# A change to a kernel

A Trainium2 kernel in raw Bass. Each change is traced through the code before it is run; then its result is given, and at the end why.

## The inputs

From the reference program:

~~~python
D_MODEL = 1024
BATCH = 1
SEQ = 256
DEPTH = 2
RMS_EPS = 1e-6
CHUNK = 128
A_HEADS = 4
A_HEAD_DIM = D_MODEL // 8
A_WIDTH = A_HEADS * A_HEAD_DIM
B_GROUP = 16
B_WIDTH = D_MODEL // 2
B_GROUPS = B_WIDTH // B_GROUP
B_STATE = 64
DT_MIN = 1e-3
DT_MAX = 1e-1
AB_IN = 2 * A_WIDTH + B_WIDTH
AB_OUT = A_WIDTH + B_WIDTH
C_HEADS = 8
QK_NOPE = 128
QK_ROPE = 64
V_HEAD = 128
Q_LORA = 384
KV_LORA = 256
C_IN = Q_LORA + KV_LORA + QK_ROPE
ROPE_THETA = 10000.0
Q_BLOCK = 128
D_FF = 2816
N_EXPERTS = 8
TOP_K = 2
D_FF_EXPERT = 3584
MOE_BLOCK = 128
kernel_name = "hybrid_sgu_s5_mla_moe_encoder"
~~~

The reference program's inputs, by name, type and shape:

~~~text
x: float32 [1, 256, 1024]
c: float32 [1, 1024]
ada_w: float32 [2, 1024, 6144]
ada_b: float32 [2, 6144]
norm_mix_g: float32 [2, 1024]
norm_ffn_g: float32 [2, 1024]
final_g: float32 [1024]
ab_w_in: float32 [1, 1024, 1536]
sgu_v_g: float32 [1, 4, 128]
sgu_w_s: float32 [1, 4, 128, 128]
sgu_b_s: float32 [1, 4, 128]
s5_lam_re: float32 [1, 2, 32, 64]
s5_lam_im: float32 [1, 2, 32, 64]
s5_log_dt: float32 [1, 2, 32]
s5_b_re: float32 [1, 2, 32, 64, 16]
s5_b_im: float32 [1, 2, 32, 64, 16]
s5_c_re: float32 [1, 2, 32, 16, 64]
s5_c_im: float32 [1, 2, 32, 16, 64]
s5_d: float32 [1, 512]
s5_w_glu: float32 [1, 512, 512]
ab_w_out: float32 [1, 1024, 1024]
ffn_w1: float32 [1, 1024, 2816]
ffn_w3: float32 [1, 1024, 2816]
ffn_w2: float32 [1, 2816, 1024]
mla_w_in: float32 [1, 1024, 704]
mla_q_norm_g: float32 [1, 384]
mla_kv_norm_g: float32 [1, 256]
mla_w_uq: float32 [1, 384, 1536]
mla_w_ukv: float32 [1, 256, 2048]
mla_w_o: float32 [1, 1024, 1024]
moe_w_router: float32 [1, 1024, 8]
moe_w1: float32 [1, 8, 1024, 3584]
moe_w3: float32 [1, 8, 1024, 3584]
moe_w2: float32 [1, 8, 3584, 1024]
~~~

## The kernel

This version passes the check below. Parts that the changes do not touch are left out, as marked.

~~~python
import concourse.bass as bass
from concourse import mybir
from contextlib import ExitStack
F32 = mybir.dt.float32
I32 = mybir.dt.int32
ALU = mybir.AluOpType
ACT = mybir.ActivationFunctionType
AX = mybir.AxisListType
P = 128
D, T = 1024, 256
KD, TT = D // P, T // P
EPS = 1e-6
HEADS_A = 4
STATE, GROUPS = 64, 32
QUADS = 4
S5_TILES = 32
BATCHES = S5_TILES // 2
F_DENSE = 2816 // P
HEADS, QT, KVT = 8, 3, 2
SCALE = (128 + 64) ** -0.5
E_N = 8
F_CHUNKS = 3584 // 512
SPILL = 3
BLOCKS = E_N + SPILL
SLOTS, ITEM = 7, 4096
TWO_PI = 6.283185307179586
ROUND = 12582912.0
ROUND12 = 3072.0
OFF = 4096.0
SIZES = ([8 * 512] * 4 + [8 * 512] * 3 + [8 * 512] * 20 + [4 * 512] + [8 * 512] * 2
# ... lines 31 to 33 left out
I_MOE = 55
MOE_ITEMS = 3 * F_CHUNKS
COLS = {}
def _cols(table, spec):
    at = 0
    for name, n in spec:
        table[name] = (at, at + n)
        at += n
    return at
N_KEEP = _cols(COLS, [("c", 8), ("ada_b", 96), ("g_mix", 16), ("g_ffn", 16), ("g_fin", 8), ("g_sgu", 4),
                      ("d_skip", 4), ("g_q", 3), ("g_kv", 2), ("half_pi", 1), ("ident", P), ("step", 8), ("down", 8)])
COLS_A = {}
N_A = _cols(COLS_A, [("b_re", 8 * P), ("b_im", 8 * P), ("c_re", S5_TILES * 32), ("c_im", S5_TILES * 32),
                     ("lam_re", 32), ("lam_im", 32), ("log_dt", 32), ("w_s", 512), ("b_s", 512), ("iota", T)])
COLS_C = {}
N_C = _cols(COLS_C, [("cos", T), ("sin", T), ("rot", P)])
COLS_D = {}
N_D = _cols(COLS_D, [("router", 64), ("iota_s", P), ("tri", P)])
def trunk(nc, x_in, keep_in, a_in, c_in, d_in, pre_in, moe_in, out, upto=4):
    ctx = ExitStack()
    with ctx:
        def sb(name, shape, dt=F32):
            return ctx.enter_context(nc.sbuf_tensor(name, shape, dt))
        def sem(name):
            return ctx.enter_context(nc.semaphore(name))
# ... lines 59 to 62 left out
        keep = sb("keep", [P, N_KEEP])
        ones = sb("ones", [P, P])
        cs = sb("cs", [P, KD])
        mod = sb("mod", [P, 96])
        gain = sb("gain", [P, 4, KD])
        var = sb("var", [P, T])
        rstd = sb("rstd", [P, T])
        ARENA = 17288
        arena = sb("arena", [P, ARENA])
        psum = ctx.enter_context(nc.psum_tensor("psum", [P, 8, 512], F32))
        bank = [psum[:, i, :] for i in range(8)]
        def kp(name):
            a, b = COLS[name]
            return keep[:, a:b]
        ident = kp("ident")
        class Phase:
            def __init__(self):
                self.at = 0
            def cut(self, *shape):
                n = 1
                for s in shape:
                    n *= s
                v = arena[:, self.at:self.at + n]
                self.at += n
                assert self.at <= ARENA, self.at
                if len(shape) == 2:
                    v = v.rearrange("p (a b) -> p a b", a=shape[0])
                if len(shape) == 3:
                    v = v.rearrange("p (a b c) -> p a b c", a=shape[0], b=shape[1])
                return v
        ph = Phase()
        pa = ph.cut(N_A)
        def ka(name):
            a, b = COLS_A[name]
            return pa[:, a:b]
        b_re = ka("b_re").rearrange("p (a b) -> p a b", a=8)
        b_im = ka("b_im").rearrange("p (a b) -> p a b", a=8)
        c_re = ka("c_re").rearrange("p (a b) -> p a b", a=32)
        c_im = ka("c_im").rearrange("p (a b) -> p a b", a=32)
        w_s = ka("w_s").rearrange("p (a b) -> p a b", a=4)
# ... lines 103 to 115 left out
        part = ph.cut(2, T)
        xre = ph.cut(2, 2, T)
        xim = ph.cut(2, 2, T)
        row = ph.cut(2, 512)
        mod_rows = [ph.cut(P), rstd[:, 0:P], rstd[:, P:2 * P]]
        ab = h
        t1, t2, zr, zi = (sq[:, 2 * i:2 * i + 2, :] for i in range(4))
        s_tmp = sq[:, 0:2, :]
        ph = Phase()
        silu_f = ph.cut(4, T)
        act_f = ph.cut(4, T)
        ph = Phase()
        pc = ph.cut(N_C)
# ... lines 129 to 144 left out
        ph = Phase()
        pd = ph.cut(N_D)
# ... lines 147 to 166 left out
        spill_int = ctx.enter_context(nc.sbuf_tensor("spill_int", [1, 8], I32))
# ... lines 168 to 170 left out
        act_own, dve_own, pool_own = sem("act_own"), sem("dve_own"), sem("pool_own")
        cs_ready, ones_ready = sem("cs_ready"), sem("ones_ready")
        sq_ready, ss_ready, var_ready, rstd_ready, xn_ready, h_act, h_dve = (
            sem(n) for n in ("sq_ready", "ss_ready", "var_ready", "rstd_ready", "xn_ready", "h_act", "h_dve"))
        row_ready, row_copied = sem("row_ready"), sem("row_copied")
        row_sent = [sem("row_sent0"), sem("row_sent1")]
        modc_ready, mod_ready = sem("modc_ready"), sem("mod_ready")
        uvb_ready, uvb_act = sem("uvb_ready"), sem("uvb_act")
        rev_ready = sem("rev_ready")
        vvar_ready, vstd_ready, v_ready = sem("vvar_ready"), sem("vstd_ready"), sem("v_ready")
# ... lines 181 to 183 left out
        vw_ready, vw_used, xs_ready, c_done, yq_ready, tab_used = (
            sem(n) for n in ("vw_ready", "vw_used", "xs_ready", "c_done", "yq_ready", "tab_used"))
# ... lines 186 to 200 left out
            sem(n) for n in ("eup", "esilu", "eact", "etr", "etr_copied", "ydone", "ye_act", "ye_dve", "sc_mm", "y_added"))
        moe_done = sem("moe_done")
        stored = sem("stored")
        modr = [sem("modrows_a"), sem("modrows_b"), sem("modrows_c")]
        block = ctx.enter_context(nc.Block())
        def ada_place(a):
            return (0, 4 * a) if a < 4 else (1, 4 * (a - 4)) if a < 12 else (2, 4 * (a - 12))
        SS_BANK = [2, 4, 0, 6, 0]
        N_NORM = {1: 1, 2: 2, 3: 3, 4: 4}[upto]
        def job_out(job):
            if job < 4:
                return qn[:, 2 * job:2 * job + 2, :]
            if job < 6:
                return qr[:, 2 * (job - 4):2 * (job - 4) + 2, :]
            if job < 10:
                return kn[:, 2 * (job - 6):2 * (job - 6) + 2, :]
            return vv[:, (job - 10) // 2, ((job - 10) % 2) * 512:((job - 10) % 2) * 512 + 512]
        def pick_at(b, i):
            flat = pick.rearrange("p a b c -> p (a b c)")
            return flat[:, bass.ds(b * (TT * P) + i * P, P)]
        def spread_at(b):
            flat = spread.rearrange("p a b -> p (a b)")
            return flat[:, bass.ds(b * T, T)]
        @block.sync
        def _(eng):
            eng.dma_start(keep[:, :], keep_in).then_inc(keep_s, 16)
            eng.dma_start(x[:, :, :], x_in).then_inc(x_in_s, 16)
            limit = [0, 30, 48, 55, 55][upto]
            for i in range(limit):
                if i >= SLOTS:
                    eng.wait_ge(items_used, i - SLOTS + 1)
                n = SIZES[i]
                eng.dma_start(ring[:, i % SLOTS, 0:n], pre_in[i, :, 0:n]).then_inc(item_in[i % SLOTS], 16)
                if i == 3:
                    eng.dma_start(pa, a_in).then_inc(pa_s, 16)
            if upto == 4:
                def expert_items(e, b):
                    for m in range(MOE_ITEMS):
                        i = I_MOE + m
                        eng.wait_ge(items_used, b * MOE_ITEMS + (i - SLOTS + 1))
                        eng.dma_start(ring[:, i % SLOTS, :], moe_in[e, m]).then_inc(item_in[i % SLOTS], 16)
                expert_items(0, 0)
                with eng.Fori(1, E_N) as b:
# ... lines 244 to 254 left out
        def _(eng):
            own = [0]
            def link(ins):
                own[0] += 1
                ins.then_inc(pool_own, 1)
                eng.wait_ge(pool_own, own[0])
            eng.wait_ge(pa_s, 16)
            eng.wait_ge(angle_ready, 1)
            for b in range(BATCHES):
                q, dr, jp = b // 4, (b // 2) % 2, b % 2
                tiles = [dr * 16 + q * 4 + 2 * jp + i for i in range(2)]
                for i, t in enumerate(tiles):
                    eng.tensor_scalar(part[:, i, :], iota_t, thi[:, t:t + 1], None, ALU.mult)
                    ins = eng.tensor_scalar(whole[:, i, :], iota_t, th[:, t:t + 1], ROUND, ALU.mult, ALU.add)
# ... lines 269 to 279 left out
            if upto >= 3:
                eng.wait_ge(x_updated, 2 * KD)
                eng.dma_start(pc, c_in).then_inc(pc_s, 16)
            if upto == 4:
                eng.wait_ge(x_updated, 3 * KD)
                eng.dma_start(pd, d_in).then_inc(pd_s, 16)
        @block.scalar
        def _(eng):
            own = [0]
            def link(ins):
                own[0] += 1
                ins.then_inc(act_own, 1)
                eng.wait_ge(act_own, own[0])
            def copy_row(a):
                eng.wait_ge(row_ready, a + 1)
                if a >= 2:
                    eng.wait_ge(row_sent[a % 2], 16 * (a // 2))
                eng.activation(row[0:1, a % 2, :], bank[a % 2][0:1, :], ACT.Copy).then_inc(row_copied, 1)
                eng.wait_ge(row_copied, a + 1)
                t, r = ada_place(a)
                eng.dma_start(mod_rows[t][r:r + 4, :], row[0:1, a % 2, :].rearrange("o (a b) -> o a b", a=4))\
                    .then_inc(row_sent[a % 2], 16)
            def norm(n, final=False):
                if n == 0:
                    eng.wait_ge(x_in_s, 16)
                else:
                    eng.wait_ge(x_updated, KD * n)
                eng.activation(sq[:, :, :], x[:, :, :], ACT.Square).then_inc(sq_ready, 1)
                if n == 0:
                    return
                norm_root(n)
                norm_apply(n, final)
            def norm_root(n):
                eng.wait_ge(var_ready, n + 1)
                eng.activation(rstd[:, :], var[:, :], ACT.Sqrt).then_inc(rstd_ready, 1)
            def norm_apply(n, final=False):
                if final:
                    return
                eng.wait_ge(xn_ready, n + 1)
                eng.wait_ge(mod_ready, 1 + (n > 0))
                sh = (n // 2) * 48 + (n % 2) * 24
                for k in range(0, KD, 2):
                    ins = eng.activation(h[:, k, :], sq[:, k, :], ACT.Identity, bias=mod[:, sh + k:sh + k + 1],
                                         scale=gain[:, n, k:k + 1])
                ins.then_inc(h_act, 1)
            eng.wait_ge(keep_s, 16)
            eng.activation(cs[:, :], kp("c"), ACT.Silu).then_inc(cs_ready, 1)
            norm(0)
            for a in range(4):
                copy_row(a)
            norm_root(0)
            eng.wait_ge(pa_s, 16)
            link(eng.activation(dt, ka("log_dt"), ACT.Exp))
            eng.wait_ge(sc1_ready, 1)
            eng.activation(mag, tmp_a, ACT.Exp).then_inc(exps_ready, 1)
            eng.wait_ge(angle_ready, 1)
            eng.activation(s1, th, ACT.Sin, scale=TWO_PI)
            link(eng.activation(tmp_b, th, ACT.Abs))
            eng.activation(c1, tmp_b, ACT.Sin, bias=kp("half_pi"), scale=-TWO_PI).then_inc(exps_ready, 1)
            norm_apply(0)
            for i in range(2):
                eng.wait_ge(uvb_ready, i + 1)
                eng.activation(ua[:, 2 * i:2 * i + 2, :], bank[2 + i][:, :].rearrange("p (a b) -> p a b", a=2),
# ... lines 343 to 346 left out
            for i in range(2):
                eng.wait_ge(uvb_ready, i + 5)
                eng.activation(ub[:, 2 * i:2 * i + 2, :], bank[6 + i][:, :].rearrange("p (a b) -> p a b", a=2),
                               ACT.Copy).then_inc(uvb_act, 1)
            eng.wait_ge(vvar_ready, 1)
            eng.activation(vstat, vstat, ACT.Sqrt).then_inc(vstd_ready, 1)
            def tables(b):
                eng.wait_ge(turn_ready, b + 1)
                if b >= 2:
                    eng.wait_ge(tab_used, b - 1)
                link(eng.activation(tab_s[:, b % 2], turn[:, b % 2], ACT.Sin, scale=TWO_PI))
                link(eng.activation(turn[:, b % 2], turn[:, b % 2], ACT.Abs))
                eng.activation(tab_c[:, b % 2], turn[:, b % 2], ACT.Sin, bias=kp("half_pi"), scale=-TWO_PI)\
                    .then_inc(tab_ready, 1)
            tables(0)
            tables(1)
            a = 4
            for b in range(BATCHES):
                for _ in range(2 if b < 4 else 1):
                    copy_row(a)
                    a += 1
                if b + 2 < BATCHES:
                    tables(b + 2)
            eng.wait_ge(yq_ready, QUADS)
# ... lines 371 to 376 left out
            if upto >= 2:
                for f in range(F_DENSE):
                    eng.wait_ge(up_ready, f + 1)
                    if f >= 4:
                        eng.wait_ge(actf_ready, f - 3)
                    eng.activation(silu_f[:, f % 4, :], bank[f % 4][:, 0:T], ACT.Silu).then_inc(silu_ready, 1)
                norm(2, upto == 2)
            if upto >= 3:
                for i in range(3):
                    eng.wait_ge(z_ready, i + 1)
                    eng.activation(z[:, 2 * i:2 * i + 2, :], bank[1 + i][:, :].rearrange("p (a b) -> p a b", a=2),
                                   ACT.Copy).then_inc(z_act, 1)
                eng.wait_ge(z_act, 3)
                eng.activation(sq[:, 0:5, :], z[:, 0:5, :], ACT.Square).then_inc(zsq_ready, 1)
                eng.wait_ge(zvar_ready, 1)
                eng.activation(rstd2, var2, ACT.Sqrt).then_inc(zstd_ready, 1)
                for job in range(0, 14, 2):
                    eng.wait_ge(qk_mm, job + 1)
                    eng.activation(job_out(job), bank[job % 4][:, :] if job >= 10 else
                                   bank[job % 4][:, :].rearrange("p (a b) -> p a b", a=2), ACT.Copy).then_inc(qk_act, 1)
                for hd in range(HEADS + 1):
                    if hd < HEADS:
# ... lines 399 to 406 left out
                    if hd >= 1:
# ... lines 408 to 411 left out
                        eng.activation(probs_t[:, g % 2], bank[2 + g % 2][:, :].rearrange("p (a b) -> p a b", a=2),
                                       ACT.Copy).then_inc(pt_ready, 1)
                norm(3, upto == 3)
            if upto == 4:
# ... lines 416 to 425 left out
                with eng.Fori(0, more + E_N) as b:
                    eng.wait_ge(hg_mm, b * 2 + 1)
                    eng.activation(hg[:, 0:4, :], bank[6][:, :].rearrange("p (a b) -> p a b", a=4), ACT.Copy).then_inc(hg_act, 1)
                    def silu(c):
                        eng.wait_ge(eup, b * F_CHUNKS + c + 1)
                        if c >= 2:
                            eng.wait_ge(eact, b * F_CHUNKS + c - 1)
                        eng.activation(silu_e[:, c % 2, :], bank[2 * (c % 2)][:, :], ACT.Silu).then_inc(esilu, 1)
                    silu(0)
                    silu(1)
                    for c in range(F_CHUNKS):
                        eng.wait_ge(etr, b * F_CHUNKS + c + 1)
                        eng.activation(act_t[:, c % 2, :], bank[6 + c % 2][:, :], ACT.Copy).then_inc(etr_copied, 1)
                        if c + 2 < F_CHUNKS:
                            silu(c + 2)
                    eng.wait_ge(ydone, b + 1)
                    eng.activation(ye[:, 0:512], bank[4][:, :], ACT.Copy).then_inc(ye_act, 1)
                norm(4, True)
        @block.vector
        def _(eng):
            own = [0]
            def link(ins):
                own[0] += 1
                ins.then_inc(dve_own, 1)
                eng.wait_ge(dve_own, own[0])
            def norm(n, final=False):
                eng.wait_ge(ss_ready, n + 1)
                link(eng.tensor_scalar(var[:, :], bank[SS_BANK[n]][:, 0:T], 1.0 / D, EPS, ALU.mult, ALU.add))
                eng.reciprocal(var[:, :], var[:, :]).then_inc(var_ready, 1)
                if n == 0:
                    return
                norm_apply(n, final)
            def norm_apply(n, final=False):
                eng.wait_ge(rstd_ready, n + 1)
                eng.tensor_tensor(sq[:, :, :], x[:, :, :], rstd[:, :].unsqueeze(1).to_broadcast([P, KD, T]), ALU.mult)\
                    .then_inc(xn_ready, 1)
                eng.wait_ge(xn_ready, n + 1)
                if final:
                    for k in range(KD):
                        ins = eng.tensor_scalar(h[:, k, :], sq[:, k, :], kp("g_fin")[:, k:k + 1], None, ALU.mult)
                else:
                    sh = (n // 2) * 48 + (n % 2) * 24
                    for k in range(1, KD, 2):
                        ins = eng.tensor_scalar(h[:, k, :], sq[:, k, :], gain[:, n, k:k + 1], mod[:, sh + k:sh + k + 1],
                                                ALU.mult, ALU.add)
                ins.then_inc(h_dve, 1)
            def make_gain(n):
                sc = (n // 2) * 48 + (n % 2) * 24 + 8
                g = kp("g_mix" if n % 2 == 0 else "g_ffn")[:, (n // 2) * 8:(n // 2) * 8 + 8]
                return eng.scalar_tensor_tensor(gain[:, n, :], mod[:, sc:sc + 8], 1.0, g, ALU.add, ALU.mult)
            def residual(count, gate_at, base_bank, ready, done):
                for m in range(KD):
                    eng.wait_ge(ready, done(m))
                    eng.scalar_tensor_tensor(x[:, m, :], bank[base_bank + m // 2][:, (m % 2) * T:(m % 2) * T + T],
                                             mod[:, gate_at + m:gate_at + m + 1], x[:, m, :], ALU.mult, ALU.add)\
                        .then_inc(x_updated, 1)
            eng.memset(ones[:, :], 1.0).then_inc(ones_ready, 1)
            eng.wait_ge(keep_s, 16)
            norm(0)
            eng.wait_ge(pa_s, 16)
            eng.wait_ge(act_own, 1)
            eng.tensor_tensor(tmp_a, ka("lam_re"), dt, ALU.mult).then_inc(sc1_ready, 1)
            link(eng.tensor_tensor(th, ka("lam_im"), dt, ALU.mult))
            link(eng.tensor_scalar(th, th, 1.0 / TWO_PI, None, ALU.mult))
            link(eng.tensor_scalar(tlo, th, ROUND, ROUND, ALU.add, ALU.subtract))
            link(eng.tensor_tensor(th, th, tlo, ALU.subtract))
            link(eng.tensor_scalar(thi, th, ROUND12, ROUND12, ALU.add, ALU.subtract))
            eng.tensor_tensor(tlo, th, thi, ALU.subtract).then_inc(angle_ready, 1)
            eng.wait_ge(modc_ready, 1)
            link(eng.tensor_tensor(mod[:, 0:16], bank[3][:, 0:16], kp("ada_b")[:, 0:16], ALU.add))
            link(make_gain(0))
            eng.sem_inc(mod_ready, 1)
            norm_apply(0)
            eng.wait_ge(exps_ready, 2)
            link(eng.tensor_tensor(s1, s1, mag, ALU.mult))
            link(eng.tensor_tensor(c1, c1, mag, ALU.mult))
# ... lines 502 to 537 left out
            eng.wait_ge(vstd_ready, 1)
            eng.tensor_tensor(v8, v8, vstat.unsqueeze(2).to_broadcast([P, 8, P]), ALU.mult).then_inc(v_ready, 1)
            def gating():
                for g in range(HEADS_A):
                    eng.wait_ge(s_ready, g // 2 + 1)
                    src = bank[6 + g // 2][:, (g % 2) * T:(g % 2) * T + T].rearrange("p (a b) -> p a b", a=TT)
                    dst = s_tmp[:, g % 2, :].rearrange("p (a b) -> p a b", a=TT)
                    link(eng.scalar_tensor_tensor(dst, src, kp("g_sgu")[:, g:g + 1],
                                                  b_s[:, g, :].unsqueeze(1).to_broadcast([P, TT, P]), ALU.mult, ALU.add))
                    ins = eng.tensor_tensor(ab[:, g, :], ua[:, g, :], s_tmp[:, g % 2, :], ALU.mult)
                    link(ins)
                eng.sem_inc(s_used, 1)
            gating()
            def combine(q):
                eng.wait_ge(c_done, 4 * (q + 1))
                yb = bank[6 + q % 2]
                link(eng.scalar_tensor_tensor(ab[:, 4 + q, :], ub[:, q, :], kp("d_skip")[:, q:q + 1], yb[:, 0:T],
                                              ALU.mult, ALU.add))
                eng.tensor_tensor(ab[:, 4 + q, :], ab[:, 4 + q, :], yb[:, T:2 * T][:, ::-1], ALU.add).then_inc(yq_ready, 1)
                eng.wait_ge(yq_ready, q + 1)
            for b in range(BATCHES):
# ... lines 559 to 563 left out
                s, c = tab_s[:, b % 2], tab_c[:, b % 2]
                eng.wait_ge(vw_ready, b + 1)
                eng.wait_ge(tab_ready, b + 1)
                eng.tensor_tensor(zr, v_ps, c, ALU.mult)
# ... lines 568 to 585 left out
                eng.wait_ge(tab_used, b + 1)
                eng.tensor_tensor(xim[:, b % 2], t1, t2, ALU.add).then_inc(xs_ready, 1)
                eng.wait_ge(xs_ready, b + 1)
                if b % 4 == 0 and b:
                    combine(b // 4 - 1)
            combine(QUADS - 1)
            eng.wait_ge(modc_ready, 3)
            eng.tensor_tensor(mod[:, 16:48], bank[0][:, 0:32], kp("ada_b")[:, 16:48], ALU.add)
            link(eng.tensor_tensor(mod[:, 48:96], bank[1][:, 0:48], kp("ada_b")[:, 48:96], ALU.add))
            make_gain(1)
            make_gain(2)
            link(make_gain(3))
# ... lines 598 to 670 left out
                def best(src, m, first):
                    link(eng.tensor_reduce(top[:, m, :], src, AX.X, ALU.max))
                    link(eng.tensor_tensor(is1, src, top[:, m, :].unsqueeze(2).to_broadcast(b3), ALU.is_equal))
                    link(eng.tensor_tensor(key, is1, down, ALU.mult))
                    link(eng.tensor_reduce(top[:, m + 1, :], key, AX.X, ALU.max))
                    link(eng.tensor_tensor(first, key, top[:, m + 1, :].unsqueeze(2).to_broadcast(b3), ALU.is_equal))
# ... lines 677 to 747 left out
        def _(eng):
            def item(i, k):
                eng.wait_ge(item_in[i % SLOTS], 16 * (i // SLOTS + 1))
                n = SIZES[i]
                return ring[:, i % SLOTS, 0:n].rearrange("p (k n) -> p k n", k=k)
            def norm_sum(n):
                eng.wait_ge(sq_ready, n + 1)
                for k in range(KD):
                    ins = eng.matmul(bank[SS_BANK[n]][:, 0:T], ones[:, :], sq[:, k, :], start=k == 0, stop=k == KD - 1)
                ins.then_inc(ss_ready, 1)
            def ada(a):
                i = a if a < 4 else I_ADA2 + a - 4
                w = item(i, KD)
                if a >= 2:
                    eng.wait_ge(row_copied, a - 1)
                for k in range(KD):
                    ins = eng.matmul(bank[a % 2][0:1, :], cs[:, k:k + 1], w[:, k, :], start=k == 0, stop=k == KD - 1)
                ins.then_inc(row_ready, 1)
                eng.wait_ge(row_ready, a + 1)
                eng.sem_inc(items_used, 1)
            def h_ready(n):
                eng.wait_ge(h_act, n + 1)
                eng.wait_ge(h_dve, n + 1)
            eng.wait_ge(ones_ready, 1)
            norm_sum(0)
            eng.wait_ge(cs_ready, 1)
            for a in range(4):
                ada(a)
            eng.wait_ge(row_sent[0], 32)
            eng.wait_ge(row_sent[1], 32)
            eng.transpose(bank[3][:, 0:16], mod_rows[0][0:16, :], ident[0:16, 0:16]).then_inc(modc_ready, 1)
            h_ready(0)
            def tiles4(i, base, ready):
                w = item(i, KD)
                for m in range(4):
                    for k in range(KD):
                        ins = eng.matmul(bank[base + m // 2][:, (m % 2) * T:(m % 2) * T + T], w[:, k, m * P:(m + 1) * P],
                                         h[:, k, :], start=k == 0, stop=k == KD - 1)
                    if m == 3:
                        ins.then_inc(items_used, 1)
                        eng.wait_ge(items_used, i + 1)
                        eng.sem_inc(ready, 1)
                    elif m == 1:
                        ins.then_inc(ready, 1)
            eng.wait_ge(mod_ready, 1)
            tiles4(I_U, 2, uvb_ready)
            w = item(I_V, KD)
# ... lines 795 to 801 left out
            def b_products(b):
                q, dr, jp = b // 4, (b // 2) % 2, b % 2
                if b == 0:
                    eng.wait_ge(uvb_act, 6)
                elif b >= 2:
                    eng.wait_ge(vw_used, b - 1)
                if dr:
                    eng.wait_ge(rev_ready, 1)
                src = ub_rev if dr else ub
                for o, mat in ((0, b_re), (T, b_im)):
                    for i in range(2):
                        r = 32 * (2 * jp + i)
                        ins = eng.matmul(bank[2 + 2 * (b % 2) + i][:, o:o + T], mat[r:r + 32, dr * 4 + q, :],
                                         src[r:r + 32, q, :], start=True, stop=True)
                ins.then_inc(vw_ready, 1)
            def c_products(b):
                q, dr, jp = b // 4, (b // 2) % 2, b % 2
                eng.wait_ge(xs_ready, b + 1)
                if q >= 2 and b % 4 == 0:
                    eng.wait_ge(yq_ready, q - 1)
                for i in range(2):
                    r, t = 32 * (2 * jp + i), dr * 16 + q * 4 + 2 * jp + i
                    o = bank[6 + q % 2][r:r + 32, dr * T:(dr + 1) * T]
                    eng.matmul(o, c_re[:, t, :], xre[:, b % 2, i, :], start=True, stop=False, tile_position=(0, r))
                    ins = eng.matmul(o, c_im[:, t, :], xim[:, b % 2, i, :], start=False, stop=True, tile_position=(0, r))
                ins.then_inc(c_done, 1)
            b_products(0)
            b_products(1)
            a = 4
            for b in range(BATCHES):
                for _ in range(2 if b < 4 else 1):
                    ada(a)
                    a += 1
                    if a == 5:
                        eng.wait_ge(v_ready, 1)
                        for g in range(HEADS_A):
                            for i in range(TT):
# ... lines 839 to 845 left out
                c_products(b)
                if b + 2 < BATCHES:
                    b_products(b + 2)
            eng.wait_ge(row_copied, 24)
            for s in row_sent:
                eng.wait_ge(s, 16 * 12)
            eng.transpose(bank[0][:, 0:32], mod_rows[1][0:32, :], ident[0:32, 0:32]).then_inc(modc_ready, 1)
            eng.transpose(bank[1][:, 0:48], mod_rows[2][0:48, :], ident[0:48, 0:48]).then_inc(modc_ready, 1)
            eng.wait_ge(gelu_ready, 1)
            w = item(I_GLU, 4)
            for m in range(4):
# ... lines 857 to 862 left out
            eng.sem_inc(items_used, 1)
            def project(first, src, base, count):
                for i in range(2):
                    w = item(first + i, KD)
                    for m in range(4):
                        t = 4 * i + m
                        for k in range(KD):
                            ins = eng.matmul(bank[base + t // 2][:, (t % 2) * T:(t % 2) * T + T], w[:, k, m * P:(m + 1) * P],
                                             src[:, k, :], start=k == 0, stop=k == KD - 1)
                        if t % 2:
                            ins.then_inc(proj_ready, 2)
                    eng.wait_ge(proj_ready, count + 4 * i + 4)
                    eng.sem_inc(items_used, 1)
# ... lines 876 to 937 left out
                def job_begin(job):
                    if job >= 4:
                        if job % 2 == 0:
                            eng.wait_ge(qk_act, job // 2 - 1)
                        else:
                            eng.wait_ge(qk_dve, job // 2 - 1)
                def two_tiles(job, w, kt, src0, col):
                    job_begin(job)
                    for i in range(2):
                        for k in range(kt):
                            ins = eng.matmul(bank[job % 4][:, i * T:(i + 1) * T], w[:, k, col + i * P:col + (i + 1) * P],
                                             z[:, src0 + k, :], start=k == 0, stop=k == kt - 1)
                    ins.then_inc(qk_mm, 1)
# ... lines 951 to 976 left out
                def scores(hd):
                    if hd >= 2:
                        eng.wait_ge(exp_ready, hd - 1)
                    r = 64 * (hd % 2)
                    for i in range(TT):
                        o = bank[hd % 2][:, i * T:(i + 1) * T]
                        eng.matmul(o, qn[:, hd, i * P:(i + 1) * P], kn[:, hd, :], start=True, stop=False)
                        ins = eng.matmul(o, qr[r:r + 64, hd // 2, i * P:(i + 1) * P], k_rope[r:r + 64, :], start=False, stop=True)
                    ins.then_inc(score_ready, 1)
                def turn_probs(hd):
                    eng.wait_ge(probs_ready, hd + 1)
                    if hd >= 2:
                        eng.wait_ge(pt_ready, hd - 1)
                    for kt in range(TT):
                        for i in range(TT):
                            ins = eng.transpose(bank[2 + hd % 2][:, kt * T + i * P:kt * T + (i + 1) * P],
                                                probs[:, hd % 2, i, kt * P:(kt + 1) * P], ident)
                    ins.then_inc(pt_mm, 1)
                def values(hd):
                    eng.wait_ge(pt_ready, hd + 1)
                    if hd >= 2:
                        eng.wait_ge(o_ready, hd - 1)
                    for kt in range(TT):
                        ins = eng.matmul(bank[4 + hd % 2][:, 0:T], vv[:, kt, hd * P:(hd + 1) * P], probs_t[:, hd % 2, kt, :],
                                         start=kt == 0, stop=kt == TT - 1)
                    ins.then_inc(o_mm, 1)
# ... lines 1003 to 1045 left out
                    def e_item(m, k):
                        i = I_MOE + m
                        eng.wait_ge(item_in[i % SLOTS], b * (16 * MOE_ITEMS // SLOTS) + 16 * (i // SLOTS + 1))
                        return ring[:, i % SLOTS, :].rearrange("p (k n) -> p k n", k=k)
# ... lines 1050 to 1072 left out
                    def e_turn(c):
                        eng.wait_ge(eact, b * F_CHUNKS + c + 1)
                        if c >= 1:
                            eng.wait_ge(etr_copied, b * F_CHUNKS + c)
                        for f in range(4):
                            ins = eng.transpose(bank[6 + c % 2][:, f * P:(f + 1) * P], act_e[:, c % 2, f * P:(f + 1) * P], ident)
                        ins.then_inc(etr, 1)
# ... lines 1080 to 1112 left out
UP_ITEM, DOWN_ITEM, MOE_ORDER = [0] * F_CHUNKS, [0] * F_CHUNKS, []
# ... lines 1114 to 1122 left out
def layout(inp):
# ... lines 1124 to 1126 left out
    def col(v):
        return np.asarray(v, f).reshape(-1, P).T
    def tiles(w, n):
        k = w.shape[0] // P
        return w.reshape(k, P, w.shape[1]).transpose(1, 0, 2).reshape(P, -1)
    out = {}
    out["x"] = np.ascontiguousarray(a["x"][0].T.reshape(KD, P, T).transpose(1, 0, 2))
    keep = np.zeros((P, N_KEEP), f)
    def put(dst, table, name, v):
        s, e = table[name]
        dst[:, s:e] = v
# ... lines 1138 to 1149 left out
    put(keep, COLS, "down", np.arange(E_N, 0, -1, dtype=f)[None, :])
    out["keep"] = keep
    pa = np.zeros((P, N_A), f)
    for name, src in (("b_re", a["s5_b_re"][0]), ("b_im", a["s5_b_im"][0])):
        m = np.zeros((4, 2, 16, 2, 4, 2, STATE), f)
        s = src.reshape(2, 4, 4, 2, STATE, 16)
        for g in range(2):
            m[:, g, :, :, :, g, :] = s[:, :, :, g].transpose(2, 4, 0, 1, 3)
        put(pa, COLS_A, name, m.reshape(P, -1))
    for name, src in (("c_re", a["s5_c_re"][0]), ("c_im", a["s5_c_im"][0])):
        m = np.zeros((2, STATE, S5_TILES, 2, 16), f)
        s = src.reshape(S5_TILES, 2, 16, STATE)
# ... lines 1162 to 1171 left out
    pc = np.zeros((P, N_C), f)
    inv = 10000.0 ** (-np.arange(0, 64, 2, dtype=f) / f(64))
    ang = np.arange(T, dtype=f)[None, :] * inv.astype(f)[:, None]
    put(pc, COLS_C, "cos", np.tile(np.cos(ang), (4, 1)))
    put(pc, COLS_C, "sin", np.tile(np.concatenate([-np.sin(ang), np.sin(ang)]), (2, 1)))
# ... lines 1177 to 1181 left out
    pd = np.zeros((P, N_D), f)
# ... lines 1183 to 1186 left out
    pre = np.zeros((I_MOE, P, ITEM), f)
    def item(i, w):
        pre[i, :, 0:w.shape[1]] = w
# ... lines 1190 to 1200 left out
        cut = slice(j * 512, min((j + 1) * 512, F_DENSE * P))
# ... lines 1202 to 1214 left out
    moe = np.zeros((E_N, MOE_ITEMS, P, ITEM), f)
# ... lines 1216 to 1223 left out
def program(nc, shapes, upto=4):
    args = [nc.dram_tensor(f"in_{n}", s, F32, kind="ExternalInput").ap() for n, s in shapes.items()]
    out = nc.dram_tensor("out_0", (P, KD, T), F32, kind="ExternalOutput").ap()
    trunk(nc, *args, out, upto=upto)
def kernel(**inputs):
    import numpy as np
    import concourse.bacc as bacc
    from concourse.bass_utils import run_bass_kernel_spmd
    arrays = layout(inputs)
    nc = bacc.Bacc("TRN2", target_bir_lowering=False, num_devices=1)
    program(nc, {n: arrays[n].shape for n in ("x", "keep", "pa", "pc", "pd", "pre", "moe")})
    r = run_bass_kernel_spmd(nc, [{f"in_{n}": v for n, v in arrays.items()}], core_ids=[0])
    y = np.asarray(r.results[0]["out_0"])
    return np.ascontiguousarray(y.transpose(1, 0, 2).reshape(D, T).T).reshape(1, T, D)
~~~

## The check

Each version is built for the chip and then run in the instruction-level simulator with its race detector on. The run must end, and the outputs must be finite and agree with the reference within bounds. A version can fail by a data race, a semaphore race, a deadlock, NaN or inf, wrong values, a read of memory that it has not written, or a refusal by the build. The simulator fills memory that was never written with NaN and refuses most reads of bytes that still belong to an earlier tile. The race detector takes semaphore waits and drains, with what follows from them, as order. Queue order serves between TensorE's matmuls and transposes, except in the row-tile case below; on another engine it does not order a compute instruction's write after an earlier compute instruction's read, whatever the distance. It also counts as data races, when nothing orders them, two engines on one PSUM bank and 32-partition quadrant, reads included; two matmuls from different row tiles of one tiling mode into one bank and quadrant; and two Pool instructions in which different Q7 cores both read or both write the same 16 partitions, the cores being counted from each operand's start partition. A wait on an engine's compute instruction covers its earlier compute instructions. Most reads of SBUF or PSUM bytes last written under another tensor's name are refused, padding included.

## Change 1, to the kernel above

~~~diff
--- before.py
+++ after.py
@@ -43,13 +43,13 @@
 N_KEEP = _cols(COLS, [("c", 8), ("ada_b", 96), ("g_mix", 16), ("g_ffn", 16), ("g_fin", 8), ("g_sgu", 4),
                       ("d_skip", 4), ("g_q", 3), ("g_kv", 2), ("half_pi", 1), ("ident", P), ("step", 8), ("down", 8)])
 COLS_A = {}
-N_A = _cols(COLS_A, [("b_re", 8 * P), ("b_im", 8 * P), ("c_re", S5_TILES * 32), ("c_im", S5_TILES * 32),
+N_A = _cols(COLS_A, [("c_re", S5_TILES * 32), ("c_im", S5_TILES * 32),
                      ("lam_re", 32), ("lam_im", 32), ("log_dt", 32), ("w_s", 512), ("b_s", 512), ("iota", T)])
 COLS_C = {}
 N_C = _cols(COLS_C, [("cos", T), ("sin", T), ("rot", P)])
 COLS_D = {}
 N_D = _cols(COLS_D, [("router", 64), ("iota_s", P), ("tri", P)])
-def trunk(nc, x_in, keep_in, a_in, c_in, d_in, pre_in, moe_in, out, upto=4):
+def trunk(nc, x_in, keep_in, a_in, b_in, c_in, d_in, pre_in, moe_in, out, upto=4):
     ctx = ExitStack()
     with ctx:
         def sb(name, shape, dt=F32):
@@ -63,11 +63,12 @@
         keep = sb("keep", [P, N_KEEP])
         ones = sb("ones", [P, P])
         cs = sb("cs", [P, KD])
+        cs_rows = sb("cs_rows", [P, KD, 32])
         mod = sb("mod", [P, 96])
         gain = sb("gain", [P, 4, KD])
         var = sb("var", [P, T])
         rstd = sb("rstd", [P, T])
-        ARENA = 17288
+        ARENA = 17040
         arena = sb("arena", [P, ARENA])
         psum = ctx.enter_context(nc.psum_tensor("psum", [P, 8, 512], F32))
         bank = [psum[:, i, :] for i in range(8)]
@@ -95,8 +96,6 @@
         def ka(name):
             a, b = COLS_A[name]
             return pa[:, a:b]
-        b_re = ka("b_re").rearrange("p (a b) -> p a b", a=8)
-        b_im = ka("b_im").rearrange("p (a b) -> p a b", a=8)
         c_re = ka("c_re").rearrange("p (a b) -> p a b", a=32)
         c_im = ka("c_im").rearrange("p (a b) -> p a b", a=32)
         w_s = ka("w_s").rearrange("p (a b) -> p a b", a=4)
@@ -116,8 +115,8 @@
         part = ph.cut(2, T)
         xre = ph.cut(2, 2, T)
         xim = ph.cut(2, 2, T)
-        row = ph.cut(2, 512)
-        mod_rows = [ph.cut(P), rstd[:, 0:P], rstd[:, P:2 * P]]
+        row = ph.cut(2, P)
+        b_mat = ph.cut(2, 8, P)
         ab = h
         t1, t2, zr, zi = (sq[:, 2 * i:2 * i + 2, :] for i in range(4))
         s_tmp = sq[:, 0:2, :]
@@ -173,8 +172,8 @@
         sq_ready, ss_ready, var_ready, rstd_ready, xn_ready, h_act, h_dve = (
             sem(n) for n in ("sq_ready", "ss_ready", "var_ready", "rstd_ready", "xn_ready", "h_act", "h_dve"))
         row_ready, row_copied = sem("row_ready"), sem("row_copied")
-        row_sent = [sem("row_sent0"), sem("row_sent1")]
-        modc_ready, mod_ready = sem("modc_ready"), sem("mod_ready")
+        col_ready, col_used, mod_ready = sem("col_ready"), sem("col_used"), sem("mod_ready")
+        b_loaded = [sem("b_loaded0"), sem("b_loaded1")]
         uvb_ready, uvb_act = sem("uvb_ready"), sem("uvb_act")
         rev_ready = sem("rev_ready")
         vvar_ready, vstd_ready, v_ready = sem("vvar_ready"), sem("vstd_ready"), sem("v_ready")
@@ -201,10 +200,8 @@
             sem(n) for n in ("eup", "esilu", "eact", "etr", "etr_copied", "ydone", "ye_act", "ye_dve", "sc_mm", "y_added"))
         moe_done = sem("moe_done")
         stored = sem("stored")
-        modr = [sem("modrows_a"), sem("modrows_b"), sem("modrows_c")]
         block = ctx.enter_context(nc.Block())
-        def ada_place(a):
-            return (0, 4 * a) if a < 4 else (1, 4 * (a - 4)) if a < 12 else (2, 4 * (a - 12))
+        ADA_OF = [(4 + 2 * b, 2) if b < 4 else (8 + b, 1) for b in range(BATCHES)]
         SS_BANK = [2, 4, 0, 6, 0]
         N_NORM = {1: 1, 2: 2, 3: 3, 4: 4}[upto]
         def job_out(job):
@@ -258,10 +255,16 @@
                 own[0] += 1
                 ins.then_inc(pool_own, 1)
                 eng.wait_ge(pool_own, own[0])
+            eng.dma_start(b_mat[:, 0], b_in[0]).then_inc(b_loaded[0], 16)
             eng.wait_ge(pa_s, 16)
             eng.wait_ge(angle_ready, 1)
             for b in range(BATCHES):
                 q, dr, jp = b // 4, (b // 2) % 2, b % 2
+                n = b // 2 + 1
+                if b % 2 == 0 and n < BATCHES // 2:
+                    if n >= 2:
+                        eng.wait_ge(vw_ready, 2 * (n - 1))
+                    eng.dma_start(b_mat[:, n % 2], b_in[n]).then_inc(b_loaded[n % 2], 16)
                 tiles = [dr * 16 + q * 4 + 2 * jp + i for i in range(2)]
                 for i, t in enumerate(tiles):
                     eng.tensor_scalar(part[:, i, :], iota_t, thi[:, t:t + 1], None, ALU.mult)
@@ -293,12 +296,8 @@
             def copy_row(a):
                 eng.wait_ge(row_ready, a + 1)
                 if a >= 2:
-                    eng.wait_ge(row_sent[a % 2], 16 * (a // 2))
-                eng.activation(row[0:1, a % 2, :], bank[a % 2][0:1, :], ACT.Copy).then_inc(row_copied, 1)
-                eng.wait_ge(row_copied, a + 1)
-                t, r = ada_place(a)
-                eng.dma_start(mod_rows[t][r:r + 4, :], row[0:1, a % 2, :].rearrange("o (a b) -> o a b", a=4))\
-                    .then_inc(row_sent[a % 2], 16)
+                    eng.wait_ge(col_ready, a - 1)
+                eng.activation(row[:, a % 2, :], bank[a % 2][:, 0:P], ACT.Copy).then_inc(row_copied, 1)
             def norm(n, final=False):
                 if n == 0:
                     eng.wait_ge(x_in_s, 16)
@@ -323,11 +322,13 @@
                                          scale=gain[:, n, k:k + 1])
                 ins.then_inc(h_act, 1)
             eng.wait_ge(keep_s, 16)
-            eng.activation(cs[:, :], kp("c"), ACT.Silu).then_inc(cs_ready, 1)
+            link(eng.activation(cs[:, :], kp("c"), ACT.Silu))
+            eng.activation(cs_rows[:, :, :], cs[:, :].unsqueeze(2).to_broadcast([P, KD, 32]), ACT.Copy).then_inc(cs_ready, 1)
             norm(0)
             for a in range(4):
                 copy_row(a)
             norm_root(0)
+            norm_apply(0)
             eng.wait_ge(pa_s, 16)
             link(eng.activation(dt, ka("log_dt"), ACT.Exp))
             eng.wait_ge(sc1_ready, 1)
@@ -336,7 +337,6 @@
             eng.activation(s1, th, ACT.Sin, scale=TWO_PI)
             link(eng.activation(tmp_b, th, ACT.Abs))
             eng.activation(c1, tmp_b, ACT.Sin, bias=kp("half_pi"), scale=-TWO_PI).then_inc(exps_ready, 1)
-            norm_apply(0)
             for i in range(2):
                 eng.wait_ge(uvb_ready, i + 1)
                 eng.activation(ua[:, 2 * i:2 * i + 2, :], bank[2 + i][:, :].rearrange("p (a b) -> p a b", a=2),
@@ -360,11 +360,9 @@
                     .then_inc(tab_ready, 1)
             tables(0)
             tables(1)
-            a = 4
             for b in range(BATCHES):
-                for _ in range(2 if b < 4 else 1):
-                    copy_row(a)
-                    a += 1
+                for i in range(ADA_OF[b][1]):
+                    copy_row(ADA_OF[b][0] + i)
                 if b + 2 < BATCHES:
                     tables(b + 2)
             eng.wait_ge(yq_ready, QUADS)
@@ -479,11 +477,21 @@
                     eng.scalar_tensor_tensor(x[:, m, :], bank[base_bank + m // 2][:, (m % 2) * T:(m % 2) * T + T],
                                              mod[:, gate_at + m:gate_at + m + 1], x[:, m, :], ALU.mult, ALU.add)\
                         .then_inc(x_updated, 1)
+            def take_columns(a):
+                eng.wait_ge(col_ready, a + 1)
+                eng.tensor_tensor(mod[:, 4 * a:4 * a + 4], bank[a % 2][:, P:2 * P:32], kp("ada_b")[:, 4 * a:4 * a + 4],
+                                  ALU.add).then_inc(col_used, 1)
+                eng.wait_ge(col_used, a + 1)
             eng.memset(ones[:, :], 1.0).then_inc(ones_ready, 1)
             eng.wait_ge(keep_s, 16)
             norm(0)
+            for a in range(4):
+                take_columns(a)
+            link(make_gain(0))
+            eng.sem_inc(mod_ready, 1)
+            norm_apply(0)
             eng.wait_ge(pa_s, 16)
-            eng.wait_ge(act_own, 1)
+            eng.wait_ge(act_own, 2)
             eng.tensor_tensor(tmp_a, ka("lam_re"), dt, ALU.mult).then_inc(sc1_ready, 1)
             link(eng.tensor_tensor(th, ka("lam_im"), dt, ALU.mult))
             link(eng.tensor_scalar(th, th, 1.0 / TWO_PI, None, ALU.mult))
@@ -491,11 +499,6 @@
             link(eng.tensor_tensor(th, th, tlo, ALU.subtract))
             link(eng.tensor_scalar(thi, th, ROUND12, ROUND12, ALU.add, ALU.subtract))
             eng.tensor_tensor(tlo, th, thi, ALU.subtract).then_inc(angle_ready, 1)
-            eng.wait_ge(modc_ready, 1)
-            link(eng.tensor_tensor(mod[:, 0:16], bank[3][:, 0:16], kp("ada_b")[:, 0:16], ALU.add))
-            link(make_gain(0))
-            eng.sem_inc(mod_ready, 1)
-            norm_apply(0)
             eng.wait_ge(exps_ready, 2)
             link(eng.tensor_tensor(s1, s1, mag, ALU.mult))
             link(eng.tensor_tensor(c1, c1, mag, ALU.mult))
@@ -588,10 +591,11 @@
                 eng.wait_ge(xs_ready, b + 1)
                 if b % 4 == 0 and b:
                     combine(b // 4 - 1)
+                for i in range(ADA_OF[b][1]):
+                    if ADA_OF[b][0] + i > 4:
+                        take_columns(ADA_OF[b][0] + i - 1)
             combine(QUADS - 1)
-            eng.wait_ge(modc_ready, 3)
-            eng.tensor_tensor(mod[:, 16:48], bank[0][:, 0:32], kp("ada_b")[:, 16:48], ALU.add)
-            link(eng.tensor_tensor(mod[:, 48:96], bank[1][:, 0:48], kp("ada_b")[:, 48:96], ALU.add))
+            take_columns(23)
             make_gain(1)
             make_gain(2)
             link(make_gain(3))
@@ -759,12 +763,17 @@
                 i = a if a < 4 else I_ADA2 + a - 4
                 w = item(i, KD)
                 if a >= 2:
-                    eng.wait_ge(row_copied, a - 1)
+                    eng.wait_ge(col_used, a - 1)
                 for k in range(KD):
-                    ins = eng.matmul(bank[a % 2][0:1, :], cs[:, k:k + 1], w[:, k, :], start=k == 0, stop=k == KD - 1)
+                    for j in range(4):
+                        ins = eng.matmul(bank[a % 2][32 * j:32 * j + 32, 0:P], cs_rows[:, k, :], w[:, k, j * P:(j + 1) * P],
+                                         start=k == 0, stop=k == KD - 1, tile_position=(0, 32 * j))
                 ins.then_inc(row_ready, 1)
                 eng.wait_ge(row_ready, a + 1)
                 eng.sem_inc(items_used, 1)
+            def ada_turn(a):
+                eng.wait_ge(row_copied, a + 1)
+                eng.transpose(bank[a % 2][:, P:2 * P], row[:, a % 2, :], ident).then_inc(col_ready, 1)
             def h_ready(n):
                 eng.wait_ge(h_act, n + 1)
                 eng.wait_ge(h_dve, n + 1)
@@ -773,9 +782,9 @@
             eng.wait_ge(cs_ready, 1)
             for a in range(4):
                 ada(a)
-            eng.wait_ge(row_sent[0], 32)
-            eng.wait_ge(row_sent[1], 32)
-            eng.transpose(bank[3][:, 0:16], mod_rows[0][0:16, :], ident[0:16, 0:16]).then_inc(modc_ready, 1)
+                if a:
+                    ada_turn(a - 1)
+            ada_turn(3)
             h_ready(0)
             def tiles4(i, base, ready):
                 w = item(i, KD)
@@ -805,34 +814,37 @@
                     eng.wait_ge(uvb_act, 6)
                 elif b >= 2:
                     eng.wait_ge(vw_used, b - 1)
+                n = b // 2
+                if jp == 0:
+                    eng.wait_ge(b_loaded[n % 2], 16 * (n // 2 + 1))
                 if dr:
                     eng.wait_ge(rev_ready, 1)
                 src = ub_rev if dr else ub
-                for o, mat in ((0, b_re), (T, b_im)):
-                    for i in range(2):
-                        r = 32 * (2 * jp + i)
-                        ins = eng.matmul(bank[2 + 2 * (b % 2) + i][:, o:o + T], mat[r:r + 32, dr * 4 + q, :],
-                                         src[r:r + 32, q, :], start=True, stop=True)
+                for i in range(2):
+                    for o in range(2):
+                        ins = eng.matmul(bank[2 + 2 * (b % 2) + i][:, o * T:(o + 1) * T],
+                                         b_mat[:, n % 2, 2 * (2 * jp + i) + o, :], src[:, q, :], start=True, stop=True)
                 ins.then_inc(vw_ready, 1)
             def c_products(b):
                 q, dr, jp = b // 4, (b // 2) % 2, b % 2
                 eng.wait_ge(xs_ready, b + 1)
                 if q >= 2 and b % 4 == 0:
                     eng.wait_ge(yq_ready, q - 1)
-                for i in range(2):
-                    r, t = 32 * (2 * jp + i), dr * 16 + q * 4 + 2 * jp + i
-                    o = bank[6 + q % 2][r:r + 32, dr * T:(dr + 1) * T]
-                    eng.matmul(o, c_re[:, t, :], xre[:, b % 2, i, :], start=True, stop=False, tile_position=(0, r))
-                    ins = eng.matmul(o, c_im[:, t, :], xim[:, b % 2, i, :], start=False, stop=True, tile_position=(0, r))
+                for mat, xs in ((c_re, xre), (c_im, xim)):
+                    for i in range(2):
+                        r, t = 32 * (2 * jp + i), dr * 16 + q * 4 + 2 * jp + i
+                        ins = eng.matmul(bank[6 + q % 2][r:r + 32, dr * T:(dr + 1) * T], mat[:, t, :], xs[:, b % 2, i, :],
+                                         start=xs is xre, stop=xs is xim, tile_position=(0, r))
                 ins.then_inc(c_done, 1)
             b_products(0)
             b_products(1)
-            a = 4
             for b in range(BATCHES):
-                for _ in range(2 if b < 4 else 1):
+                for i in range(ADA_OF[b][1]):
+                    a = ADA_OF[b][0] + i
                     ada(a)
-                    a += 1
-                    if a == 5:
+                    if a > 4:
+                        ada_turn(a - 1)
+                    if a == 4:
                         eng.wait_ge(v_ready, 1)
                         for g in range(HEADS_A):
                             for i in range(TT):
@@ -846,11 +858,7 @@
                 c_products(b)
                 if b + 2 < BATCHES:
                     b_products(b + 2)
-            eng.wait_ge(row_copied, 24)
-            for s in row_sent:
-                eng.wait_ge(s, 16 * 12)
-            eng.transpose(bank[0][:, 0:32], mod_rows[1][0:32, :], ident[0:32, 0:32]).then_inc(modc_ready, 1)
-            eng.transpose(bank[1][:, 0:48], mod_rows[2][0:48, :], ident[0:48, 0:48]).then_inc(modc_ready, 1)
+            ada_turn(23)
             eng.wait_ge(gelu_ready, 1)
             w = item(I_GLU, 4)
             for m in range(4):
@@ -1150,12 +1158,13 @@
     put(keep, COLS, "down", np.arange(E_N, 0, -1, dtype=f)[None, :])
     out["keep"] = keep
     pa = np.zeros((P, N_A), f)
-    for name, src in (("b_re", a["s5_b_re"][0]), ("b_im", a["s5_b_im"][0])):
-        m = np.zeros((4, 2, 16, 2, 4, 2, STATE), f)
+    m = np.zeros((4, 2, 4, 2, 16, 4, 2, 2, STATE), f)
+    for n, src in enumerate((a["s5_b_re"][0], a["s5_b_im"][0])):
         s = src.reshape(2, 4, 4, 2, STATE, 16)
-        for g in range(2):
-            m[:, g, :, :, :, g, :] = s[:, :, :, g].transpose(2, 4, 0, 1, 3)
-        put(pa, COLS_A, name, m.reshape(P, -1))
+        for pr in range(4):
+            for g in range(2):
+                m[:, :, pr, g, :, pr, n, g, :] = s[:, :, pr, g].transpose(1, 0, 3, 2)
+    out["pb"] = m.reshape(8, P, 8, P)
     for name, src in (("c_re", a["s5_c_re"][0]), ("c_im", a["s5_c_im"][0])):
         m = np.zeros((2, STATE, S5_TILES, 2, 16), f)
         s = src.reshape(S5_TILES, 2, 16, STATE)
@@ -1231,7 +1240,7 @@
     from concourse.bass_utils import run_bass_kernel_spmd
     arrays = layout(inputs)
     nc = bacc.Bacc("TRN2", target_bir_lowering=False, num_devices=1)
-    program(nc, {n: arrays[n].shape for n in ("x", "keep", "pa", "pc", "pd", "pre", "moe")})
+    program(nc, {n: arrays[n].shape for n in ("x", "keep", "pa", "pb", "pc", "pd", "pre", "moe")})
     r = run_bass_kernel_spmd(nc, [{f"in_{n}": v for n, v in arrays.items()}], core_ids=[0])
     y = np.asarray(r.results[0]["out_0"])
     return np.ascontiguousarray(y.transpose(1, 0, 2).reshape(D, T).T).reshape(1, T, D)
~~~

### Trace

1. Hunks in order.
- `COLS_A` loses `b_re`/`b_im` (2048 floats); `trunk` gains `b_in`.
- New `cs_rows` [P, 8, 32]; `ARENA` goes from 17288 to 17040.
- `row` becomes `cut(2, P)`, `mod_rows` goes, `b_mat` `cut(2, 8, P)` arrives.
- Semaphores: `row_sent`, `modc_ready`, `modr` go; `col_ready`, `col_used`, `b_loaded[2]` arrive. `ADA_OF` replaces `ada_place`.
- Pool: DMAs into `b_mat`, with waits on `vw_ready`.
- Scalar: `copy_row` copies 128 partitions, `cs_rows` is built, `norm_apply(0)` moves earlier, the loop uses `ADA_OF`.
- Vector: `take_columns`, `norm_apply(0)` moves earlier, `act_own` wait 1 becomes 2.
- TensorE: `ada` with column tiles, `ada_turn`, `b_products` with K=128, `c_products` reordered.
- Host: `pb` built and passed.

2. Space. Arena 17040·4 = 68160 B; ring, if 7·4096 floats, 114688 B; `x`, `h`, `sq`, if separate [P, 8, 256], 24576 B; `keep` 302 floats = 1208; `ones` 512, `cs` 32, `cs_rows` 1024, `mod` 384, `gain` 128, `var` and `rstd` 2048. The sum is 212760 B against about 208 KiB, and `spill_int` makes 212792. The change adds 1024 − 992 = 32 B. It fits on these assumptions, with little left; further tensors in lines 59-62 and 147-170 cannot be seen. Phase A changes by −2048 − 768 − 128 + 2048 = −896 floats, so it needs at most 16392 ≤ 17040. Whether some other phase exceeds 17040 lies in lines left out.

3. Host layout. `m` is [q, dr, pr, g, h, pr, n, g, state]; reshaped to (8, P, 8, P), its first index is 2q+dr. With b = 4q+2dr+jp, `n = b // 2` = 2q+dr. The third index is 2·pr+n, and the code uses `2 * (2 * jp + i) + o`. The source `s[:, :, pr, g]` is [dr, q, state, h], and `transpose(1, 0, 3, 2)` gives [q, dr, h, state], matching the basic-index target. Foreign rows are zero, so K=128 over `src[:, q, :]` gives the old 32-row product; the old code read all those rows by quarters, so they are written. The argument order x, keep, pa, pb, pc agrees with `trunk`.

4. `ada` values. Quadrant j of `bank[a % 2]` columns 0:128 holds 32 equal rows of chunk j. All 128 partitions are written before `copy_row` reads them. After the transpose, column 128+32j is chunk j; `P:2 * P:32` picks 128, 160, 192, 224, four columns for `mod[:, 4a:4a+4]`. a=23 ends at 96. Old placement was the same.

5. Do the four interleaved groups in one bank clear one another's bits? Each output is exactly one quadrant (M=32), and the Trainium skill's PSUM page limits the cleared region to the bank × the quadrants written, calling groups in different quadrants independent. The same holds in `c_products`, whose groups i=0 and i=1 sit at r=32(2jp) and the next quadrant; `start=xs is xre` is true on the first matrix only. Row tile is 0 everywhere with K=128, so no row-tile clash arises. `ada_turn` follows a finished group.

6. Bank 0/1 ordering. `copy_row(a)` reads after `row_ready >= a+1`. `ada_turn(a)` writes the same bank after `row_copied >= a+1`; `take_columns(a)` reads after `col_ready >= a+1`; `ada(a+2)` waits `col_used >= a+1`. TensorE completes matmuls in program order, so `row_ready` on the last of 32 covers them all. `row` slot reuse: `copy_row(a)` waits `col_ready >= a-1`, which is turn a−2. Each pair is closed.

7. Deadlock at the start. TensorE runs ada 0, 1, turn 0, ada 2 (`col_used` 1), turn 1, and so on. Vector's `norm(0)` needs only `ss_ready`, then takes 0 to 3. Scalar copies 0 to 3, then `norm_root(0)`, then waits `mod_ready` and `xn_ready`; vector has issued both without needing `pa_s`. `act_own` 2 is now the `dt` link, since the `cs` link is 1.

8. Deadlock in the loop. Trip 0: ada(4) needs take 2; the `v_ready` block still follows ada(4); ada(5) needs take 3; turn(4) needs scalar's `copy_row(4)`, after tables 0 and 1, which need Pool batches 0 and 1 that have no `vw_ready` wait. Vector ends trip 0 with take 4.
Trip 1: ada(6) needs take 4, turn(5), then ada(7) needs `col_used` 6. Is take 5 stuck behind something TensorE has yet to issue? Vector's batch 1 needs `vw_ready` 2, from before the loop, and tables 1; then take 5 needs turn(5), already issued. Turn(6) needs `copy_row(6)`, after tables(2), hence Pool batch 2, which waits `vw_ready` 2. It moves.
Trip 4: ada(12) needs take 10 of trip 3; vector's `combine(0)` needs `c_done` 4, from TensorE trip 3. Trip 15: ada(23), turn(22), take 22; after the loop turn(23) and `take_columns(23)` follow. No cycle in printed lines.

9. `b_mat`. Load n is issued at b=2(n−1) and overwrites n−2, whose batches end at `vw_ready` = 2(n−1), the value waited. Slot waits `16 * (n // 2 + 1)` give 16, 16, 32, 32 up to 64. A later DMA on one semaphore is issued only after TensorE passed the earlier wait. Pool at b=4 needs `vw_ready` 4, from `b_products(3)` at the end of trip 1, which needs tables 1 and vector batches 0 and 1 only. Odd batches rely on the even batch's wait on the same queue.

10. Shifted arena. `silu_f`/`act_f` (2048 floats) now lie over `c_re`/`c_im`. Scalar writes `silu_f` after `up_ready`, from TensorE later than every `c_products`; completion there is in program order. `pc` waits `x_updated` 16. `b_mat`'s last reads precede any later phase likewise.

11. Moved `norm_apply(0)`. Scalar reads `sq` before `exps_ready`, so vector's later scratch writes in `sq` are covered by `exps_ready` 2. Bank 2's norm sum is read before `h_dve`. Whether `dt` or `tmp_a` alias `h` is in lines left out; `s1` and `c1` outlived the old `norm_apply`, so at least those do not.

12. `cs_rows` is read after `cs_ready`, with `cs` linked first. `mod` reads follow `col_used`, waited by vector itself, then `mod_ready`. Removed waits on `row_sent` and `modc_ready` go with their increments.

13. Weighing: no fault was found. The tightest points are the SBUF total and the riskiest new access, `ada(a)` overwriting a bank that vector reads, closed by `eng.wait_ge(col_used, a - 1)`. The forecast is a pass.

Verdict before the run: it passes the check (chance of passing: 83 in 100).

### Result

The version passed the check.

## Why change 1 passed

A near version failed with a data race:

~~~text
PsumBankConflict: PSUM bank conflict (core 0): DVE READ(psum) and the earlier PE WRITE(psum) both use PSUM bank 1, partitions 0-31, and nothing orders them: the earlier instruction is PE instruction #297 and engine DVE is only synchronized with PE instructions through #268.
Prior Instruction I-2946 :  PE Matmult out=[dt.float32@psum_set+512:[[4096, 32], [1, 128]]] in=[dt.float32@ring_set+7680:[[28672, 128], [1, 128]], dt.float32@cs_rows_set+224:[[256, 128], [1, 32]]] start_tensor_calc=False stop_tensor_calc=True tile_size=(128, 32) tile_position=(0, 0) 
[cut]
~~~

From that version to this one:

~~~diff
--- before.py
+++ after.py
@@ -593,5 +593,6 @@
                     combine(b // 4 - 1)
                 for i in range(ADA_OF[b][1]):
-                    take_columns(ADA_OF[b][0] + i - 1)
+                    if ADA_OF[b][0] + i > 4:
+                        take_columns(ADA_OF[b][0] + i - 1)
             combine(QUADS - 1)
             take_columns(23)
~~~

The likeliest place to break is the handshake on banks 0 and 1. `ada(a)` refills `bank[a % 2]` after `eng.wait_ge(col_used, a - 1)`. That count means "columns of `a - 2` read" only if each `take_columns(a)` runs once, in order.

Vector takes 0 to 3 before the loop. Trip 0 has `ADA_OF[0]` = (4, 2), so its first pass would call `take_columns(3)` again. The line `if ADA_OF[b][0] + i > 4:` skips that; the second pass takes 4. Later trips take 5 to 22, and `take_columns(23)` closes: 24 takes.

The near version lacks the guard. Its second `take_columns(3)` passes at once, since `col_ready` is already 4, and reads bank 1. `ada(5)` writes bank 1 after `col_used >= 4`, which the first take 3 met. Nothing orders the two.

The message fits: a DVE read against PE #297, writing `psum_set+512` (bank 1), with `cs_rows_set+224` (k = 7) and partitions 0-31 (j = 0). That the matmul belongs to `ada(5)` is likely; the message does not name `a`. The extra increment also leaves `col_used` one ahead, so later waits would guard a take too early (not run).

The rule, two engines on one bank and quadrant unordered, is stated by the check and the message. The Trainium skill's PSUM page describes the same collision as a hardware error.

The trace in hindsight. The forecast was right. Step 6 decided it, with step 8: `ada(a+2)` waits `col_used >= a+1`, and "Vector ends trip 0 with take 4". The trace did not examine the guard `> 4` or count the takes, on which that wait depends.

Step 9 is false in "needs tables 1 and vector batches 0 and 1 only". Trip 1 issues `ada_turn(6)` before `b_products(3)`; it needs `copy_row(6)`, which follows `tables(2)` and so Pool batch 2, as step 8 says. Pool reaches batch 2 before b = 4, so no cycle follows.

Steps 2, 10 and 11 leaned on left-out lines. The result settles that the build found the space and that the simulator met no fault from the phase sizes or aliases of `dt` and `tmp_a`.

To carry over. When a PSUM bank is handed back by a counting semaphore and its reader is split between a prologue and a loop, list the reader's calls by index and check that each occurs exactly once, because one repeated call both reads a bank already released and shifts every later wait.
